# A change to a kernel

A Trainium2 kernel in raw Bass. Each change is traced through the code before it is run; then its result is given, and at the end why.

## The inputs

From the reference program:

~~~python
D_MODEL = 1024
BATCH = 1
SEQ = 256
DEPTH = 2
A_HEADS = 4
A_KEY_DIM = 128
A_VAL_DIM = 128
A_KEY_WIDTH = A_HEADS * A_KEY_DIM
A_WIDTH = A_HEADS * A_VAL_DIM
HGRN_CHUNK = 64
B_WIDTH = D_MODEL - A_WIDTH
B_BLOCKS = 8
B_BLOCK_DIM = B_WIDTH // B_BLOCKS
B_CONV = 4
RG_C = 8.0
C_HEADS = 16
C_HEAD_DIM = D_MODEL // C_HEADS
Q_BLOCK = 128
D_FF = 2816
FFN_CONV = 3
EPS = 1e-6
N_EVEN = (DEPTH + 1) // 2
N_ODD = DEPTH // 2
EVEN_SIZES = (A_KEY_WIDTH, A_KEY_WIDTH, A_WIDTH, A_WIDTH, B_WIDTH, B_WIDTH)
EVEN_IN = sum(EVEN_SIZES)
ODD_SIZES = (D_MODEL, D_MODEL, D_MODEL, C_HEADS)
ODD_IN = sum(ODD_SIZES)
N_MIXERS = 2
N_EVEN_2 = (DEPTH + 1) // 2
N_ODD_2 = DEPTH // 2
MLA_HEADS = 16
QK_NOPE = 64
QK_ROPE = 32
V_DIM = 64
Q_LORA = 384
KV_LORA = 256
MLA_IN = Q_LORA + KV_LORA + QK_ROPE
ROPE_THETA = 10000.0
NEG_INF = -1e30
S5_GROUP = 16
S5_GROUPS = D_MODEL // S5_GROUP
S5_STATE = 64
DT_MIN = 0.001
DT_MAX = 0.1
N_EXPERTS = 8
TOP_K = 2
D_FF_EXPERT = 3584
def setup_inputs(seed=0):
    out = dict(first_inputs(seed))
    for name, value in second_inputs(seed + 1).items():
        if name != "x":
            out[name + "_2"] = value
    return out
def setup_inputs(seed=0):
    import zlib
    import numpy as np
    out = dict(_drawn_inputs(seed))
    spreads = {}
    factors = {'hgrn_lb_logits': 4.924,
     'rg_ba': 8.0,
     'rg_bx': 8.0,
     'ffn_conv_b': 3.364,
     'mix_norm_2': 2.893,
     'mla_q_norm_2': 8.0,
     'mla_kv_norm_2': 5.224,
     's5_lambda_re_2': 64.0,
     's5_lambda_im_2': 26.824,
     's5_log_dt_2': 39.2,
     's5_b_re_2': 59.384,
     's5_b_im_2': 50.248,
     's5_c_re_2': 29.936,
     's5_c_im_2': 51.24,
     'ffn_norm_2': 3.825}
    for name, (base, spread) in spreads.items():
        noise = np.random.default_rng([zlib.crc32(name.encode()), seed]).standard_normal(out[name].shape)
        drawn = base * np.exp(spread * noise) if base else spread * noise
        out[name] = __import__('jax').numpy.asarray(drawn.astype(out[name].dtype))
    for name, factor in factors.items():
        out[name] = (out[name] * factor).astype(out[name].dtype)
    return out
~~~

## The kernel

This version passes the check below. Parts that the changes do not touch are left out, as marked.

~~~python
from contextlib import ExitStack
import numpy as np
import concourse.bass as bass
from concourse import mybir
P = 128
T = 256
D = 1024
KD = D // P
HEADS = 16
HD = D // HEADS
ROPE = 32
EPS = 1e-6
# ... lines 13 to 20 left out
EXPERTS = 8
FE = 3584
FE_TILES = FE // P
Q_LORA, KV_LORA = 384, 256
S5_TILES = 32
SLOTS = 4
SLOT = 6144
UNIT_TILES = 6
WORK = 4
HALF = SLOT // 2
HALVES = 7
SPREAD_AT, PLACE_AT, GATHER_AT = 2, 6, 10
CAP = 96
# ... lines 34 to 75 left out
FFN = {"ffn0": FF_TILES, "ffn1": FF_TILES, "ffn2": FF_TILES, "moe": EXPERTS * FE_TILES}
FT0, _t = {}, 0
for _name, _c in FFN.items():
    FT0[_name] = _t
# ... lines 80 to 122 left out
    def wait(self, n=None):
        self.eng.wait_ge(self.sem, self.n if n is None else n)
def build_program(nc, a):
    ctx = ExitStack()
    with ctx:
# ... lines 128 to 131 left out
        slots = [sb(f"slot{i}", [P, SLOT]) for i in range(SLOTS)]
# ... lines 133 to 145 left out
        wr = sb("wr", [P, KD, EXPERTS])
# ... lines 147 to 152 left out
        crowded = sb("crowded", [P, 1], mybir.dt.int32)
# ... lines 154 to 159 left out
        before = cst[:, CST["before"]:CST["before"] + P]
# ... lines 161 to 165 left out
        ps = ctx.enter_context(nc.psum_tensor("ps", [P, 8, 512], F32))
# ... lines 167 to 172 left out
        def y_sum(d):
            return ps[:, d // 5, d % 5 * CAP:d % 5 * CAP + CAP]
        def pair(f, k):
            return ps[:, 4 + f % 2 * 2 + k, 0:T]
# ... lines 177 to 187 left out
        sq_ready = sem("sq_ready")
        sum_ready = sem("sum_ready")
        rms_ready = sem("rms_ready")
        rstd_ready = sem("rstd_ready")
        tile_ready = sem("tile_ready")
        tile_taken = sem("tile_taken")
        up_ready = sem("up_ready")
        gate_init = sem("gate_init")
        gate_conv = sem("gate_conv")
        gate_act = sem("gate_act")
        val_init = sem("val_init")
        conv_step = sem("conv_step")
        hid_ready = sem("hid_ready")
        acc_ready = sem("acc_ready")
        mix_ready = sem("mix_ready")
        act_own, dve_own = sem("act_own"), sem("dve_own")
        hg = {n: sem("hg_" + n) for n in (
            "forget", "logf", "bcum", "decay", "exps", "gated", "vturned", "vtaken", "scores",
            "scopied", "masked", "kturned", "ktaken", "upd", "state", "out", "outtaken", "total",
            "root", "lbdiff", "lbexp")}
        rg = {n: sem("rg_" + n) for n in (
            "softplus", "rate", "conv", "product", "gates", "decay", "square", "root")}
        at = {n: sem("at_" + n) for n in (
            "flog", "fbias", "logsig", "c", "vtile", "vtaken", "scores", "max", "exp", "prob",
            "pturned", "eventaken", "oddtaken", "out", "posrow", "poscol", "reduced", "trig", "turned", "roped")}
        s5 = {n: sem("s5_" + n) for n in (
            "dt", "angle", "mag", "trig", "bbar", "bturned", "btaken", "steps", "turns", "phase", "sincos",
            "bu", "rotated", "turned", "sums", "state", "y", "ysum", "z")}
        rt = {n: sem("rt_" + n) for n in (
            "logits", "diff", "exp", "comb", "spread", "taken")}
        moe_loaded = [sem(f"moe_loaded{i}") for i in range(HALVES)]
        moe_free = sem("moe_free")
        mo = {n: sem("mo_" + n) for n in (
            "sel", "pos", "posm", "flag", "hturned", "htaken", "pick", "gathered", "xready", "place",
            "yetaken", "yturned", "yeready", "spread", "added", "weighted", "pturned")}
        out_turned, out_taken, out_stored = sem("out_turned"), sem("out_taken"), sem("out_stored")
        kh, lf, bc, eb, en, ed = (part(4 * i, 4) for i in range(6))
        qd, kd, ku, oo, rr = lf, en, ed, kh, bc
        st = part(24, 6)
        vt = vtok[0:CHUNK].rearrange("p a (b n) -> p (a b) n", n=P)
        kt = yT[0:CHUNK].rearrange("p a (b n) -> p (a b) n", n=P)
        sc = hT[0:CHUNK, 0:4].rearrange("p a n -> p (a n)")
        xc = part(30, 4).rearrange("p (a n) -> p a n", a=4)
        rm = part(34, 4).rearrange("p (a n) -> p a n", a=4)
        ra, gr_, gi_ = hT[:, 4:8], mixT[:, 4:8], sq[:, 4:8]
        gbuf, vbuf, hid = ([part(4 * k + i) for i in range(4)] for k in range(3))
        gnorm, vnorm = ([part(24 + 2 * k + i) for i in range(2)] for k in range(2))
        cum, fz, fa = (scr[0:HEADS, i * T:(i + 1) * T] for i in range(3))
        negc = scr[0:HEADS, 4 * T:4 * T + 3 * P]
        mraw = part(0, 6).rearrange("p (a n) -> p a n", a=6)
        mnorm = part(6, 5).rearrange("p (a n) -> p a n", a=5)
        qpe_raw = part(12, 4).rearrange("p (a n) -> p a n", a=4)
        kpe, cos, sin, ang, turns, red, mag_ = (part(16 + i) for i in range(7))
        posf = scr[0:1, 24 * T:25 * T]
        onesrow = scr[0:1, 25 * T:25 * T + P]
        tmp = part(30, 2).rearrange("p (a n) -> p a n", a=2)
        pbuf, pTs = ([scr[:, (at_ + 3 * i) * P:(at_ + 3 * i + 3) * P] for i in range(4)]
                     for at_ in (2 * 26, 2 * 32))
        fours = [part(4 * i, 4).rearrange("p (a n) -> p a n", a=4) for i in range(8)]
        sv = fours[0]
        ss, scs, sA, sB, sC, sD = zip(fours[1:7], (
            fours[7], proj[:, 16:20], mixT[:, 0:4], mixT[:, 4:8], proj[:, 8:12], proj[:, 12:16]))
        xg = [part(i, 3).rearrange("p (a n) -> p a n", a=KD) for i in (12, 29)]
        ye = part(18, 4)[0:CAP]
        pick = part(22)[:, 0:2 * CAP].rearrange("p (g n) -> p g n", g=2)
        weighted = part(17)[:, 0:2 * CAP].rearrange("p (g n) -> p g n", g=2)
        place = part(23)[0:CAP]
        ysum = part(26, 3).rearrange("p (a n) -> p a n", a=KD)
        posm = part(24)[:, 0:2 * 8].rearrange("p (g n) -> p g n", g=2)
        sel = part(25)[:, 0:2 * 8].rearrange("p (g n) -> p g n", g=2)
        s5p = part(34, 2).rearrange("p (a n) -> p a n", a=16)
        bexp = mixT[:].rearrange("p a n -> p (a n)").rearrange("p (r t c) -> p r t c", r=2, t=S5_TILES)
        bbar = proj[:, 8:16].rearrange("p a n -> p (a n)").rearrange("p (r t c) -> p r t c", r=2,
                                                                   t=S5_TILES)
        bT = vtok[:].rearrange("p r (q n) -> p r q n", n=P)
        cT = yT[:].rearrange("p a n -> p (a n)").rearrange("p (r q n) -> p r q n", r=2, q=KD)
        DT, LA, ANG, TRN, RED, MAG, SIN, ABS, COS, AR, AI, DEN, GR, GI, PHI, S1 = range(16)
        (LMAX, LD0, LD1, LD2, LSUM, LREC, LB, OML, SPA, SPE, SPL, SPM, SP4, SP8, LG0, LG1, MX0, MX1,
         IX0, IX1, CB0, CB1, GA, GB) = range(24)
        scale_of = {"fox": 1.0, "mla": float(np.float32((HD + ROPE) ** -0.5))}
# ... lines 268 to 273 stand in the diff
            sp.dma_start(proj[:, 0:8].rearrange("p a n -> p (a n)").rearrange(
                "p (g d) -> p g d", g=2), a["x"].rearrange("g p d -> p g d")).then_inc(x_loaded, 16)
            for dst, name in ((cst[:, :], "cst"), (vec[:, :], "vec"), (wf[:, :, :], "wf"),
                              (wr[:, :, :], "wr"), (rgw[:, :, :, :], "rgw"),
                              (pos_i[:, :], "positions")):
                sp.dma_start(dst, a[name]).then_inc(small_loaded, 16)
            for name in STREAM:
                sizes, u0, w = phase_units(name), UNIT0[name], a["w_" + name]
                def load(u, unit, name=name, sizes=sizes, w=w, u0=u0):
                    sp.wait_ge(slot_free, unit + u0 + 1)
                    sp.dma_start(slots[(u0 + u) % SLOTS][:, 0:sizes[u]],
                                 w[bass.ds(unit, 1), :, 0:sizes[u]].rearrange("o p n -> p (o n)")
                                 ).then_inc(slot_loaded[(u0 + u) % SLOTS], 16)
                fours = len(sizes) // SLOTS if name in FFN else 0
                if fours:
                    with sp.Fori(0, fours) as i:
                        for u in range(SLOTS):
                            load(u, i * SLOTS + u)
                for u in range(fours * SLOTS, len(sizes)):
                    load(u, u)
                if name == "ffn2":
                    sp.wait_ge(x_ready, 6 * KD)
# ... lines 296 to 312 stand in the diff
                    :, g * D:(g + 1) * D]).then_inc(out_stored, 16)
            sp.wait_ge(out_stored, 32)
        @block.gpsimd
        def _(pool):
            pool.memset(ones[:, :], 1.0).then_inc(cleared, 1)
            pool.memset(xbp[:, :, 0:3], 0.0).then_inc(cleared, 1)
            pool.wait_ge(hg["scopied"], 2)
            pool.affine_select(out=sc, in_=sc, pattern=[[0, 16], [1, CHUNK]], base=0,
                               channel_multiplier=-1, compare_op=ALU.is_ge, fill=0.0
                               ).then_inc(hg["masked"], 1)
            def phase(q):
                if q >= 2:
                    pool.wait_ge(s5["state"], q - 1)
                pool.wait_ge(s5["steps"], 4 * (q + 1))
                pool.tensor_scalar(ss[q % 2], sv, ROUND, -ROUND, ALU.add, ALU.add
                                   ).then_inc(s5["turns"], 1)
                pool.wait_ge(s5["turns"], q + 1)
                pool.tensor_tensor(sv, sv, ss[q % 2], ALU.subtract).then_inc(s5["phase"], 1)
            def difference(q):
                pool.wait_ge(s5["turned"], q + 1)
                pool.tensor_tensor(sC[q % 2], sC[q % 2], sD[q % 2], ALU.subtract
                                   ).then_inc(s5["sums"], 1)
            phase(0)
            for q in range(KD):
                difference(q)
                if q + 1 < KD:
                    phase(q + 1)
        @block.scalar
        def _(act):
            own = Order(act, act_own)
            def squares(name, src, ready, first, at_=0):
                for c in range(dict(NORMS)[name]):
                    act.wait_ge(ready, first + c + 1)
                    act.activation(sq[:, at_ + c], src[:, c], ACT.Square).then_inc(sq_ready, 1)
            def root(name):
                n = NORM_NO[name]
                act.wait_ge(sum_ready, n + 1)
                if n:
                    act.wait_ge(rstd_ready, n)
                act.activation(rms[:, :], sum_of(name), ACT.Sqrt, bias=EPS,
                               scale=1.0 / (P * dict(NORMS)[name])).then_inc(rms_ready, 1)
            def pre_norm(name):
                squares(name, xT, x_ready, (X_VERSION[name] - 1) * KD)
                root(name)
            def take(phase, i, dst, func=ACT.Copy, **kw):
                n = TILE0[phase] + i
                act.wait_ge(tile_ready, n + 1)
                src = ps[:, 2 + n % 2, 0:T] if phase == "s5_in" else work(n)
                act.activation(dst, src, func, **kw).then_inc(tile_taken, 1)
            def post_linear_norm(phase, name):
                for i in range(KD + 1):
                    if i < KD:
                        take(phase, i, yT[:, i])
                    if i:
                        act.wait_ge(tile_taken, TILE0[phase] + i)
                        act.activation(sq[:, i - 1], yT[:, i - 1], ACT.Square).then_inc(sq_ready, 1)
                root(name)
            def post_ffn_norm(no, name):
                for i in range(KD):
                    act.wait_ge(acc_ready, no * KD + i // 2 * 2 + 2)
                    act.activation(sq[:, i], acc(i), ACT.Square).then_inc(sq_ready, 1)
                root(name)
            def hgrn_rglru():
                for i in range(4):
                    take("even_in", i, proj[:, i], ACT.Silu)
                for i in range(4, 8):
                    take("even_in", i, proj[:, i], ACT.Sigmoid)
                for i in range(8, 12):
                    take("even_in", i, proj[:, i])
                for i in range(12, 16):
                    take("even_in", i, proj[:, i], ACT.Sigmoid)
                act.wait_ge(hg["forget"], 4)
                act.activation(lf, proj[:, 4:8].rearrange("p a n -> p (a n)"), ACT.Ln
                               ).then_inc(hg["logf"], 1)
                for i in range(16, 20):
                    take("even_in", i, xbp[:, i - 16, 3:3 + T])
                act.wait_ge(hg["bcum"], 4)
                act.activation(eb, bc, ACT.Exp).then_inc(hg["exps"], 1)
                act.activation(en, bc, ACT.Exp, scale=-1.0).then_inc(hg["exps"], 1)
                act.wait_ge(hg["decay"], 1)
# ... lines 393 to 476 left out
            def feed_forward(phase, conv):
                layer = {"ffn0": 0, "ffn1": 1}.get(phase, 0)
                def hidden(j, f, i):
                    n = f + FT0[phase]
                    if phase == "moe":
                        act.wait_ge(up_ready, 2 * n + 1)
                        act.activation(gbuf[j % 4], pair(j, 0), ACT.Silu).then_inc(gate_act, 1)
                        return
                    act.wait_ge(up_scaled, 2 * n + 1)
                    if not conv:
                        act.activation(gbuf[j % 4], gnorm[j % 2], ACT.Silu).then_inc(gate_act, 1)
                        return
                    bias = vec[:, bass.ds(VEC["ffn_conv_b"] + layer * 2 * FF_TILES + f, 1)]
                    tap = vec[:, bass.ds(VEC["ffn_conv_w"] + (layer * 3 + 2) * 2 * FF_TILES + f, 1)]
                    bias_v = vec[:, bass.ds(VEC["ffn_conv_b"] + (layer * 2 + 1) * FF_TILES + f, 1)]
                    tap_v = vec[:, bass.ds(
                        VEC["ffn_conv_w"] + ((layer * 3 + 2) * 2 + 1) * FF_TILES + f, 1)]
                    act.activation(gbuf[j % 4], gnorm[j % 2], ACT.Identity, bias=bias, scale=tap
                                   ).then_inc(gate_init, 1)
                    act.wait_ge(gate_conv, n + 1)
                    act.activation(gbuf[j % 4], gbuf[j % 4], ACT.Gelu_apprx_tanh
                                   ).then_inc(gate_act, 1)
                    act.wait_ge(up_scaled, 2 * n + 2)
                    act.activation(vbuf[j % 4], vnorm[j % 2], ACT.Identity, bias=bias_v,
                                   scale=tap_v).then_inc(val_init, 1)
                loops = (FFN[phase] - (4 if phase == "ffn2" else 0)) // 4
                with act.Fori(0, loops) as i:
                    for j in range(4):
                        hidden(j, i * 4 + j, i)
                for f in range(loops * 4, FFN[phase]):
                    hidden(f, f, 0)
                    if phase == "ffn2" and f in (FFN[phase] - 6, FFN[phase] - 5):
                        s5_parameters(f - (FFN[phase] - 6))
            def s5_parameters(k):
                if k == 0:
                    act.activation(s5p[:, DT], v("log_dt", 0, 32), ACT.Exp).then_inc(s5["dt"], 1)
                    return
                act.wait_ge(s5["angle"], 1)
                act.activation(s5p[:, MAG], s5p[:, LA], ACT.Exp).then_inc(s5["mag"], 1)
                act.activation(s5p[:, SIN], s5p[:, RED], ACT.Sin).then_inc(s5["trig"], 1)
                own.mark(act.activation(s5p[:, ABS], s5p[:, RED], ACT.Abs))
                own.wait()
                act.activation(s5p[:, COS], s5p[:, ABS], ACT.Sin, scale=-1.0,
                               bias=float(np.pi / 2)).then_inc(s5["trig"], 1)
            def mla():
                pre_norm("m0")
                for i in range(6):
                    take("mla_in", i, mraw[:, i])
                squares("mq", mraw, tile_taken, TILE0["mla_in"])
                squares("mkv", mraw[:, 3:5], tile_taken, TILE0["mla_in"] + 3, at_=3)
                root("mq")
                act.wait_ge(at["reduced"], 1)
                act.activation(sin, red, ACT.Sin).then_inc(at["trig"], 1)
                own.mark(act.activation(mag_, red, ACT.Abs))
                own.wait()
                act.activation(cos, mag_, ACT.Sin, scale=-1.0, bias=float(np.pi / 2)
                               ).then_inc(at["trig"], 1)
                root("mkv")
                for i in range(8):
                    take("mla_uq", i, proj[:, i])
                for i in range(8, 12):
                    take("mla_uq", i, qpe_raw[:, i - 8])
                for i in range(8):
                    take("mla_uk", i, proj[:, 8 + i])
                take_values(4)
                attention("mla")
                for i in range(KD):
                    take("mla_o", i, yT[:, i])
            def s5_mixer():
                pre_norm("m2")
                def steps(q):
                    if q:
                        act.wait_ge(s5["phase"], q)
                    for j in range(4):
                        act.activation(sv[:, j], time_row, ACT.Copy,
                                       scale=s5p[:, PHI, 4 * q + j:4 * q + j + 1]
                                       ).then_inc(s5["steps"], 1)
                def sincos(q):
                    act.wait_ge(s5["phase"], q + 1)
                    act.activation(ss[q % 2], sv, ACT.Sin, scale=TWO_PI_SAFE
                                   ).then_inc(s5["sincos"], 1)
                    own.mark(act.activation(scs[q % 2], sv, ACT.Abs))
                    own.wait()
                    act.activation(scs[q % 2], scs[q % 2], ACT.Sin, scale=-TWO_PI_SAFE,
                                   bias=float(np.pi / 2)).then_inc(s5["sincos"], 1)
                    act.wait_ge(s5["sincos"], 2 * q + 2)
                    if q + 1 < KD:
                        steps(q + 1)
                act.wait_ge(s5["angle"], 2)
                steps(0)
                for b in range(4):
                    act.wait_ge(s5["bturned"], b + 1)
                    act.activation(vtok[:, b // 2, (b % 2) * 512:(b % 2) * 512 + 512],
                                   ps[:, 4 + b, :], ACT.Copy).then_inc(s5["btaken"], 1)
                for q in range(KD):
                    take("s5_in", q, proj[:, q])
                    sincos(q)
                for q in range(KD):
                    act.wait_ge(s5["ysum"], q + 1)
                    act.activation(hT[:, q], sq[:, q], ACT.Gelu_apprx_tanh).then_inc(s5["z"], 1)
                for j in range(KD):
# ... lines 578 to 589 stand in the diff
                    for b in range(4):
                        act.wait_ge(rt["spread"], b + 1)
                        act.activation(mixT[:, 2 * b:2 * b + 2].rearrange("p a n -> p (a n)"),
                                       ps[:, b, :], ACT.Copy).then_inc(rt["taken"], 1)
                    feed_forward("moe", False)
                with act.Else():
                    experts_gathered()
            def router():
                pre_norm("m3")
                act.wait_ge(rt["diff"], 2)
                act.activation(tiny[:, GA:GA + 1, 0:2], tiny[:, GA:GA + 1, 0:2], ACT.Exp
                               ).then_inc(rt["exp"], 1)
                for b in range(4):
                    act.wait_ge(mo["hturned"], b + 1)
                    act.activation(vtok[:, b // 2, (b % 2) * 512:(b % 2) * 512 + 512],
                                   ps[:, 4 + b, :], ACT.Copy).then_inc(mo["htaken"], 1)
            act.wait_ge(small_loaded, 16 * 6)
            act.wait_ge(hg["lbdiff"], 3)
            act.activation(tiny[:, LD0:LD0 + 3, 0:4], tiny[:, LD0:LD0 + 3, 0:4], ACT.Exp
                           ).then_inc(hg["lbexp"], 1)
            own.mark(act.activation(tiny[:, SPA, 0:4], v("rg_lambda", 0, 4), ACT.Abs))
            own.wait()
            own.mark(act.activation(tiny[:, SPE, 0:4], tiny[:, SPA, 0:4], ACT.Exp, scale=-1.0))
            own.wait()
            act.activation(tiny[:, SPL, 0:4], tiny[:, SPE, 0:4], ACT.Ln, bias=1.0
                           ).then_inc(rg["softplus"], 1)
            pre_norm("n0")
            hgrn_rglru()
            post_linear_norm("even_out", "n1")
            pre_norm("n2")
            feed_forward("ffn0", True)
            post_ffn_norm(0, "n3")
            pre_norm("n4")
            fox()
            post_linear_norm("odd_out", "n5")
            pre_norm("n6")
            feed_forward("ffn1", True)
            post_ffn_norm(1, "n7")
            mla()
            pre_norm("m1")
            feed_forward("ffn2", False)
            s5_mixer()
            router()
            experts()
            pre_norm("mf")
            for b in range(4):
                act.wait_ge(out_turned, b + 1)
                act.activation(proj[:, 2 * b:2 * b + 2].rearrange("p a n -> p (a n)"), ps[:, b, :],
                               ACT.Copy).then_inc(out_taken, 1)
        @block.tensor
        def _(pe):
            def need(phase, u):
                n = UNIT0[phase] + u
                pe.wait_ge(slot_loaded[n % SLOTS], LOADED[n])
                return slots[n % SLOTS]
            def total(name, at_=0):
                tiles = dict(NORMS)[name]
                if NORM_NO[name]:
                    pe.wait_ge(rms_ready, NORM_NO[name])
                for c in range(tiles):
                    pe.wait_ge(sq_ready, SQ0[name] + max(c, 1) + 1)
                    m = pe.matmul(sum_of(name), ones[:, :], sq[:, at_ + c], start=c == 0,
                                  stop=c == tiles - 1, skip_group_check=True)
                m.then_inc(sum_ready, 1)
            def linear(phase, src, ready, first, some=None, ring=WORK, bank0=4):
                tiles, k = LINEAR[phase]
                per = UNIT_TILES if k == KD else tiles
                for i in some or range(tiles):
                    n = TILE0[phase] + i
                    if i % per == 0 or some:
                        w = need(phase, i // per)
                    if n >= ring:
                        pe.wait_ge(tile_taken, n - ring + 1)
                    for c in range(k):
                        if i == 0:
                            pe.wait_ge(ready, first + c + 1)
                        o = ((i % per) * k + c) * P
                        m = pe.matmul(ps[:, bank0 + n % ring, 0:T], w[:, o:o + P], src[:, c],
                                      start=c == 0, stop=c == k - 1, skip_group_check=True)
                    m.then_inc(tile_ready, 1)
# ... lines 670 to 672 left out
            def feed_forward(phase):
                n_ft = FFN[phase]
                def up(f, i):
                    u, half = f // FT_UNIT, f % FT_UNIT
                    n = UNIT0[phase] + u
                    w = slots[n % SLOTS]
                    if half == 0:
                        pe.wait_ge(slot_loaded[n % SLOTS], LOADED[n] + i * 16)
                    for k in range(2):
                        for c in range(KD):
                            o = ((k * FT_UNIT + half) * KD + c) * P
                            m = pe.matmul(pair(f, k), w[:, o:o + P], hT[:, c], start=c == 0,
                                          stop=c == KD - 1, skip_group_check=True)
                        m.then_inc(up_ready, 1)
                def down(f, i, first=False, last=False):
                    u, half = f // FT_UNIT, f % FT_UNIT
                    w = slots[(UNIT0[phase] + u) % SLOTS]
                    pe.wait_ge(hid_ready, i * 8 + (FT0[phase] + f + 1))
# ... lines 691 to 701 left out
                for c in range(KD):
                    pe.wait_ge(h_ready, H0[LATE[phase]] + c + 1)
                    for k in range(2):
                        o = (k * FT_UNIT * KD + c) * P
                        m = pe.matmul(pair(0, k), w[:, o:o + P], hT[:, c], start=c == 0,
                                      stop=c == KD - 1, skip_group_check=True)
                        if c == KD - 1:
                            m.then_inc(up_ready, 1)
# ... lines 710 to 713 left out
                with pe.Fori(0, loops) as i:
# ... lines 715 to 969 left out
            def half_slot(f, e):
                h = f % HALVES
                pe.wait_ge(moe_loaded[h], e * (16 * FE_TILES // HALVES) + 16 * (f // HALVES + 1))
                return slots[h // 2][:, h % 2 * HALF:(h % 2 + 1) * HALF]
            def experts_dense():
                for e in range(EXPERTS):
# ... lines 976 to 985 left out
                with pe.Fori(0, EXPERTS) as e:
                    def up(f):
                        w = half_slot(f, e)
                        for k in range(2):
                            for c in range(KD):
                                o = (k * KD + c) * P
                                m = pe.matmul(pair(f, k), w[:, o:o + P], hT[:, c], start=c == 0,
                                              stop=c == KD - 1, skip_group_check=True)
                            m.then_inc(up_ready, 1)
                    def down(f):
                        h = f % HALVES
                        pe.wait_ge(hid_ready, e * FE_TILES + (FT0["moe"] + f + 1))
                        for d in range(KD):
                            o = h % 2 * HALF + (2 * KD + d) * P
                            m = pe.matmul(acc(d), slots[h // 2][:, o:o + P], hid[f % 4],
                                          start=False, stop=False, skip_group_check=True)
                        m.then_inc(moe_free, 1)
                    up(0)
                    for f in range(FE_TILES):
                        if f + 1 < FE_TILES:
                            up(f + 1)
                        down(f)
                pe.wait_ge(moe_free, HALVES + EXPERTS * FE_TILES)
                pe.sem_inc(acc_ready, KD)
            def experts_gathered():
                def gather(e, bank0):
                    pe.wait_ge(mo["pick"], 2 * e + 2)
                    for b in range(2):
                        for k in range(4):
                            c = 4 * b + k
                            for g in range(2):
                                for s in range(0, P, STRIP):
                                    m = pe.matmul(ps[s:s + STRIP, bank0 + b, k * CAP:(k + 1) * CAP],
# ... lines 1019 to 1022 left out
                def turn_sums(e):
                    pe.wait_ge(mo["yetaken"], 2 * e + 2)
                    for d in range(KD):
                        m = pe.transpose(ps[0:CAP, 2 + d // 4, d % 4 * P:d % 4 * P + P], ysum[:, d],
# ... lines 1027 to 1029 left out
                def turn_place(e):
                    pe.wait_ge(mo["weighted"], 2 * e + 2)
                    pe.wait_ge(mo["added"], e * KD + 2)
                    for g in range(2):
                        m = pe.transpose(ps[0:CAP, 2, g * P:(g + 1) * P], weighted[:, g], ident)
# ... lines 1035 to 1043 left out
                def up(e, f):
# ... lines 1045 to 1047 left out
                    for k in range(2):
                        for c in range(KD):
                            for s in range(0, P, STRIP):
                                o = (k * KD + c) * P + s
                                m = pe.matmul(pair(f, k)[s:s + STRIP, 0:CAP],
                                              w[:, o:o + STRIP], xg[e % 2][:, c], start=c == 0,
                                              stop=c == KD - 1, skip_group_check=True)
                        m.then_inc(up_ready, 1)
                def down(e, f):
                    h = f % HALVES
                    pe.wait_ge(hid_ready, e * FE_TILES + FT0["moe"] + f + 1)
                    if f == 0 and e:
                        pe.wait_ge(mo["yetaken"], 2 * e)
                    for d in range(KD):
                        for s in range(0, P, STRIP):
                            o = h % 2 * HALF + (2 * KD + d) * P + s
                            m = pe.matmul(y_sum(d)[s:s + STRIP], slots[h // 2][:, o:o + STRIP],
                                          hid[f % 4][:, 0:CAP], start=f == 0 and d % 5 == 0,
                                          stop=f == FE_TILES - 1, skip_group_check=True)
                    m.then_inc(moe_free, 1)
                gather(0, 4)
                up(0, 0)
                for e in range(EXPERTS):
                    for f in range(FE_TILES):
                        if f + 1 < FE_TILES:
                            up(e, f + 1)
                        elif e + 1 < EXPERTS:
# ... lines 1075 to 1082 left out
                        if f == GATHER_AT and e + 1 < EXPERTS:
# ... lines 1084 to 1086 left out
                turn_sums(EXPERTS - 1)
                for d in range(KD):
                    spread(EXPERTS - 1, d)
            def experts():
                pe.sem_inc(moe_free, HALVES)
                pe.wait_ge(rt["comb"], 2)
                pe.wait_ge(mo["flag"], 1)
                pe.wait_ge(mo["posm"], 2)
                pe.wait_ge(mo["htaken"], 4)
                with pe.If(pe.value_load(crowded[0:1, 0:1], min_val=0, max_val=1) == 1):
                    experts_dense()
                with pe.Else():
# ... lines 1099 to 1137 left out
        def _(dve):
# ... lines 1139 to 1296 left out
            def feed_forward(phase, conv):
# ... lines 1298 to 1300 left out
                def taps(k, f, half):
                    return vec[:, bass.ds(
# ... lines 1303 to 1312 left out
                def hidden(j, f, cb):
                    n, g, u = f + FT0[phase], gbuf[j % 4], vbuf[j % 4]
                    if cb is None:
                        for half, scaled in enumerate((gnorm, vnorm)):
                            dve.wait_ge(up_ready, 2 * n + half + 1)
                            dve.tensor_tensor(scaled[j % 2], pair(j, half), rstd[:, :], ALU.mult
# ... lines 1319 to 1325 left out
                    elif cb is not None:
                        dve.wait_ge(up_ready, 2 * n + 2)
                        dve.tensor_tensor(u, pair(j, 1), cb, ALU.mult).then_inc(conv_step, 1)
                        dve.wait_ge(conv_step, n - FT0["moe"] + (3 * FT0["ffn2"] + 1))
# ... lines 1330 to 1332 left out
                    dve.wait_ge(gate_act, n + 1)
                    dve.tensor_tensor(hid[j % 4], g, u, ALU.mult).then_inc(hid_ready, 1)
                if phase == "moe":
                    with dve.Fori(0, EXPERTS) as e:
                        with dve.Fori(0, FE_TILES // 4) as i:
                            for j in range(4):
                                hidden(j, e * FE_TILES + i * 4 + j,
                                       mixT[:, bass.ds(e, 1), :].rearrange("p o n -> p (o n)"))
# ... lines 1341 to 1346 left out
                with dve.Fori(0, loops) as i:
# ... lines 1348 to 1482 left out
            def router():
# ... lines 1484 to 1514 left out
                dve.tensor_scalar(crowded[:, :], tiny[:, LMAX, 0:1], float(CAP), None, ALU.is_gt
                                  ).then_inc(mo["flag"], 1)
# ... lines 1517 to 1524 left out
            def experts_gathered():
                count = cst[:, CST["time"] + T // 2:CST["time"] + T // 2 + CAP]
# ... lines 1527 to 1530 left out
                def take_input(e, bank0):
                    for b in range(2):
                        dve.wait_ge(mo["gathered"], 2 * e + b + 1)
                        dve.tensor_copy(xg[e % 2][:, 4 * b:4 * b + 4],
                                        ps[:, bank0 + b, 0:4 * CAP].rearrange(
# ... lines 1536 to 1541 left out
                def hidden(e, f):
                    n = e * FE_TILES + FT0["moe"] + f
                    dve.wait_ge(up_ready, 2 * n + 2)
                    dve.wait_ge(gate_act, n + 1)
                    dve.tensor_tensor(hid[f % 4][:, 0:CAP], gbuf[f % 4][:, 0:CAP],
                                      pair(f, 1)[:, 0:CAP], ALU.mult).then_inc(hid_ready, 1)
                def take_sums(e):
                    dve.wait_ge(moe_free, HALVES + (e + 1) * FE_TILES)
                    for d, n in ((0, 5), (5, 3)):
                        dve.tensor_copy(ysum[:, d:d + n], ps[:, d // 5, 0:n * CAP].rearrange(
                            "p (a n) -> p a n", a=n)).then_inc(mo["yetaken"], 1)
                def take_turned(e):
                    for b in range(2):
                        dve.wait_ge(mo["yturned"], 2 * e + b + 1)
                        dve.tensor_copy(ye[:, b * 512:(b + 1) * 512], ps[0:CAP, 2 + b, :]
# ... lines 1557 to 1563 left out
                for e in range(EXPERTS):
                    for f in range(FE_TILES):
# ... lines 1566 to 1571 left out
                        if f == PLACE_AT - 2:
# ... lines 1573 to 1575 left out
                            if e + 1 < EXPERTS:
                                dve.wait_ge(mo["gathered"], 2 * e + 2)
                                picks(e + 1)
                        if f == PLACE_AT:
                            dve.wait_ge(mo["pturned"], e + 1)
                            dve.tensor_copy(place, ps[0:CAP, 2, 0:T]).then_inc(mo["place"], 1)
                        if f == GATHER_AT and e + 1 < EXPERTS:
                            take_input(e + 1, 2)
                    take_sums(e)
                take_turned(EXPERTS - 1)
                for d in range(KD):
                    add(EXPERTS - 1, d)
                dve.wait_ge(mo["added"], 2 + EXPERTS * KD)
                dve.sem_inc(x_ready, KD)
            def experts():
                dve.sem_inc(mo["added"], 2)
                with dve.If(dve.value_load(crowded[0:1, 0:1], min_val=0, max_val=1) == 1):
                    dve.wait_ge(rt["taken"], 4)
                    feed_forward("moe", False)
                    add_accumulated(3)
                with dve.Else():
# ... lines 1597 to 1640 left out
            dve.wait_ge(mo["flag"], 1)
# ... lines 1642 to 1662 left out
def layouts(i):
# ... lines 1664 to 1691 left out
    w = np.empty((EXPERTS, FE_TILES, P, 3, KD, P), np.float32)
    for k, name in enumerate(("moe_w_gate_2", "moe_w_up_2")):
        w[:, :, :, k] = i[name][0].reshape(EXPERTS, KD, P, FE_TILES, P).transpose(0, 3, 2, 1, 4)
    w[:, :, :, 2] = i["moe_w_down_2"][0].reshape(EXPERTS, FE_TILES, P, KD, P)
    f["w_moe"] = w.reshape(EXPERTS * FE_TILES, P, HALF)
    f["wr"] = i["moe_w_router_2"][0].reshape(KD, P, EXPERTS).transpose(1, 0, 2)
# ... lines 1698 to 1754 left out
~~~

## The check

Each version is built for the chip and then run in the instruction-level simulator with its race detector on. The run must end, and the outputs must be finite and agree with the reference within bounds. A version can fail by a data race, a semaphore race, a deadlock, NaN or inf, wrong values, a read of memory that it has not written, or a refusal by the build. The simulator fills memory that was never written with NaN and refuses most reads of bytes that still belong to an earlier tile.

## Change 1, to the kernel above

~~~diff
--- before.py
+++ after.py
@@ -268,6 +268,10 @@
         at0 = {"fox": 0, "mla": HEADS}
         mix_at = {"fox": KD, "mla": 2 * KD}
         mix0 = {"even_out": 0, "odd_out": KD, "mla_o": 2 * KD}
+        def half_of(h):
+            return slots[h // 2][:, h % 2 * HALF:(h % 2 + 1) * HALF]
+        def w_half(unit):
+            return a["w_moe"][bass.ds(unit, 1)].rearrange("o p n -> p (o n)")
         block = ctx.enter_context(nc.Block())
         @block.sync
         def _(sp):
@@ -296,17 +300,22 @@
                     sp.dma_start(cT, a["s5_cT"]).then_inc(s5_loaded, 16)
                     sp.dma_start(bexp, a["s5_b"]).then_inc(s5_loaded, 16)
             def load_half(h, unit):
-                sp.dma_start(slots[h // 2][:, h % 2 * HALF:(h % 2 + 1) * HALF],
-                             a["w_moe"][bass.ds(unit, 1)].rearrange("o p n -> p (o n)")
-                             ).then_inc(moe_loaded[h], 16)
+                sp.dma_start(half_of(h), w_half(unit)).then_inc(moe_loaded[h], 16)
             for h in range(HALVES):
                 sp.wait_ge(slot_free, SLOTS + max(n for n in range(len(LOADED))
                                                   if n % SLOTS == h // 2) + 1)
                 load_half(h, h)
-            with sp.Fori(1, EXPERTS * FE_TILES // HALVES) as i:
-                for h in range(HALVES):
-                    sp.wait_ge(moe_free, i * HALVES + h + 1)
-                    load_half(h, i * HALVES + h)
+            sp.wait_ge(mo["flag"], 1)
+            with sp.If(sp.value_load(crowded[0:1, 0:1], min_val=0, max_val=1) == 1):
+                with sp.Fori(1, EXPERTS * FE_TILES // HALVES) as i:
+                    for h in range(HALVES):
+                        sp.wait_ge(moe_free, i * HALVES + h + 1)
+                        load_half(h, i * HALVES + h)
+            with sp.Else():
+                with sp.Fori(1, EXPERTS * FE_TILES // HALVES) as i:
+                    for h in range(0, HALVES, 2):
+                        sp.wait_ge(moe_free, i * HALVES + h + 1)
+                        load_half(h, i * HALVES + h)
             for g in range(2):
                 sp.wait_ge(out_taken, 2 * (g + 1))
                 sp.dma_start(a["out"][g], proj[:, 0:8].rearrange("p a n -> p (a n)")[
@@ -578,12 +587,22 @@
                     take("s5_glu", 2 * j, mixT[:, j])
                     take("s5_glu", 2 * j + 1, sq[:, j], ACT.Sigmoid)
             def experts_gathered():
-                with act.Fori(0, EXPERTS * FE_TILES // 4) as i:
-                    for j in range(4):
-                        n = i * 4 + (FT0["moe"] + j)
-                        act.wait_ge(up_ready, 2 * n + 1)
-                        act.activation(gbuf[j][:, 0:CAP], pair(j, 0)[:, 0:CAP], ACT.Silu
-                                       ).then_inc(gate_act, 1)
+                def activate(i, h):
+                    act.wait_ge(up_ready, 2 * (i * HALVES + (FT0["moe"] + h)) + 1)
+                    act.activation(gbuf[h % 4][:, 0:CAP], pair(h % 4, 0)[:, 0:CAP], ACT.Silu
+                                   ).then_inc(gate_act, 1)
+                def load(i, h):
+                    act.wait_ge(moe_free, i * HALVES + (HALVES + h + 1))
+                    act.dma_start(half_of(h), w_half(i * HALVES + (HALVES + h))
+                                  ).then_inc(moe_loaded[h], 16)
+                activate(0, 0)
+                with act.Fori(0, EXPERTS * FE_TILES // HALVES - 1) as i:
+                    for h in range(HALVES):
+                        activate(i, h + 1)
+                        if h % 2:
+                            load(i, h)
+                for h in range(1, HALVES):
+                    activate(EXPERTS * FE_TILES // HALVES - 1, h)
             def experts():
                 act.wait_ge(mo["flag"], 1)
                 with act.If(act.value_load(crowded[0:1, 0:1], min_val=0, max_val=1) == 1):
~~~

### Trace

1. Inventory, in the order of the diff.
   - Hunk 1 adds `half_of(h)` (the slot half, 3072 columns) and `w_half(unit)` (a view of `w_moe` in DRAM).
   - Hunk 2 rewrites `load_half` with the two helpers. It adds a wait on `mo["flag"]`, a load of `crowded` on the sync engine and an If/Else. In the If arm sync loads all seven halves; in the Else arm it loads halves 0, 2, 4, 6.
   - Hunk 3 replaces the ScalarE loop of `experts_gathered`. `activate(i, h)` touches `up_ready`, `pair` banks 4 and 6, `gbuf[0..3]` and `gate_act`. `load(i, h)` touches `moe_free`, odd halves and `moe_loaded[h]`.

2. Helpers. `half_of` is the old destination expression unchanged. `w_half(unit)` is the old source with `bass.ds(unit, 1)`. `w_moe` has 224 units of width HALF = 3072, so shapes agree. The highest unit in the sync loop is 31*7+6 = 223. ScalarE's last load is i = 30, h = 5: 30*7+12 = 222. Units 7 to 223 are covered once: even h by sync, odd h by ScalarE for i = 0..30. Coverage is complete.

3. Is `crowded` written before sync reads it? VectorE writes it with `dve.tensor_scalar(crowded[:, :], ...).then_inc(mo["flag"], 1)`, and sync has `sp.wait_ge(mo["flag"], 1)` just before `value_load`. The first seven halves are issued before that wait, so the prologue cannot starve on it. Every engine branches on the same value. Closed by the flag wait.

4. Can the ScalarE loads overwrite a half still in use? `load(0, 1)` waits `moe_free >= 0*7 + 7+1+1 = 9`. PE adds HALVES = 7 first, then one per `down`, so 9 means `down` of tiles 0 and 1 is done. The up weights of tile 1 were read earlier on PE, whose matmuls complete in program order. Unit 8 then goes to half 1. Middle: i = 15, h = 3 waits 105+11 = 116 = 7+109, that is tiles 0..108 done; tile 108 = 15*7+3. Correct. Last: i = 30, h = 5 waits 210+13 = 223 = 7+216, tile 215 = 30*7+5. Correct.

5. Do two issuers on `moe_loaded[1]` mix increments? Sync issues the first 16. ScalarE issues the next only after `moe_free` shows tile 1 consumed, which needed `moe_loaded[1] >= 16`. Each later load is gated the same way, so a partial count from two DMAs in flight cannot meet a wait. Per expert the count is 16*28/7 = 64, matching `half_slot`. No semaphore race here.

6. Can ScalarE waiting for a load block the chain? Order is activate tile h+1, then load after `down(h)`. PE issues `up(h+1)` before `down(h)`, and `down(h)` needs `hid_ready` of tile h, which needs `gate_act` of tile h, already issued. PE's next need is `up(h+2)` after `down(h)`; its gate activation follows the load's issue. For h = 1, `up(8)` needs the load issued after `activate(0, 2)`, well before. No cycle appears. Across experts, lines 1075 to 1082 are left out, so their exact order cannot be confirmed.

7. Counts of activations: 1 + 31*7 + 6 = 224, so `gate_act` ends at the same total. `up_ready` threshold is `2*(FT0 + 7i + h) + 1`, correct for global tile t = 7i+h. Numbers of waits are right; the buffers remain.

8. Buffers. The old code used j with t = 4i+j, so j equals t mod 4. The new code uses `gbuf[h % 4]` and `pair(h % 4, 0)` with t = 7i+h. PE writes `pair(f, k)`, bank 4 + f%2*2 + k, with f the tile in the expert; VectorE reads `gbuf[f % 4]`. Since 28 is divisible by 4, those follow t mod 2 and t mod 4. First trips: i = 0, h = 0..7 gives t = h, all correct, including (0, 7): t = 7, gbuf[3], bank 6.

9. Trip i = 1. `activate(1, 1)` is t = 8. PE wrote its gate into `pair(8, 0)` = bank 4. ScalarE reads `pair(1, 0)` = bank 6 and writes `gbuf[1]`. VectorE, released by `gate_act`, reads `gbuf[8 % 4]` = `gbuf[0]`, the gate of tile 4. The value is stale and finite. Nothing re-aligns until 7i is divisible by 4: i = 1, 2, 3 mod 4 are off, and odd i also picks the wrong bank.

10. Does the wrong bank also break ordering? PE runs `up(8)`, `down(7)`, `up(9)`, `down(8)`. `up(9)` writes bank 6. Before it, PE has waited only for `hid_ready` of tile 7, which implies the gate activation of tile 7, not of tile 8. The half needed by tile 9 is h = 2, which sync loads after `down(2)`; that says nothing about ScalarE at tile 8. So ScalarE's read of bank 6 for tile 8, released by the first `up_ready` of tile 8, is unordered with PE's write of bank 6 for tile 9. In the aligned layout bank 6 for tile 9 is protected by tile 7's `hid_ready`; here that protection covers the wrong reader. The Trainium skill's PSUM page says a TensorE write and a ScalarE read on one bank and quadrant at once is a collision that hardware does not arbitrate. Lines 1045 to 1047 at the head of `up` are left out; the verdict assumes no ScalarE wait there.

11. A second unordered pair, in SBUF. At i = 3, `activate(3, 2)` is t = 23 and writes `gbuf[2]`. VectorE reads `gbuf[22 % 4]` = `gbuf[2]` for t = 22. ScalarE's wait at t = 23 is `up_ready` for tile 23, and PE issues `up(23)` before `down(22)`, so VectorE's product for tile 22 need not be finished. Nothing printed orders this write after that read.

12. The last tiles: i = 31, 7*31 = 217, 217 mod 4 = 1, so `activate(31, 1..6)` uses shifted buffers too. The fault recurs throughout all experts.

13. Weighing. The load split, flag read and semaphore counts hold. The rotation by h instead of the global tile fails from tile 8 on. It makes gates wrong whenever the gathered branch runs, and leaves the bank 6 access of ScalarE unordered with PE's next write. With the race detector active, that conflict arises inside expert 0, before outputs are compared; wrong values would be the result if the detector stayed silent. The forecast is a data race first, wrong values as the runner-up.

Verdict before the run: it fails with a data race (chance of passing: 3 in 100).

### Result

The version failed with a data race.

~~~text
PsumBankConflict: PSUM bank conflict (core 0): PE WRITE(ps) and the earlier Activation READ(ps) both use PSUM bank 6, partitions 0-31, and nothing orders them: the earlier instruction is Activation instruction #617 and engine PE is only synchronized with Activation instructions through #616.
Prior Instruction I-1837 : ACT Activation wait:S[up_ready]>=R[Activation_tmp_1834] out=[dt.float32@scr_set+256:[[9728, 128], [1, 96]]] in=[dt.float32@ps_set+3072:[[4096, 128], [1, 96]], 0, 1, 0] func=ActivationFunctionType.Silu  update:S[gate_act]++1
Current Instruction I-6706 :  PE Matmult wait:S[moe_loaded2]>=32 out=[dt.float32@ps_set+3072:[[4096, 64], [1, 96]]] in=[dt.float32@scr_set+3072:[[9728, 128], [1, 96]], dt.float32@slot1_set:[[6144, 128], [1, 64]]] start_tensor_calc=True stop_tensor_calc=False tile_size=(128, 64) tile_position=(0, 0) 
~~~

## Trying a fix

Steps 9 and 10 found this: Activation #617 (I-1837) is `activate(1, 1)`, tile 8, reading bank 6 (3072/512) and writing `gbuf[1]` (`scr_set+256`). PE's I-6706, waiting `moe_loaded2` >= 32, starts tile 9 there. Buffers need the tile's own index, so a trip must span 28 tiles.

~~~diff
--- before.py
+++ after.py
@@ -588,20 +588,23 @@
                     take("s5_glu", 2 * j + 1, sq[:, j], ACT.Sigmoid)
             def experts_gathered():
-                def activate(i, h):
-                    act.wait_ge(up_ready, 2 * (i * HALVES + (FT0["moe"] + h)) + 1)
-                    act.activation(gbuf[h % 4][:, 0:CAP], pair(h % 4, 0)[:, 0:CAP], ACT.Silu
+                def activate(e, f):
+                    act.wait_ge(up_ready, 2 * (e * FE_TILES + (FT0["moe"] + f)) + 1)
+                    act.activation(gbuf[f % 4][:, 0:CAP], pair(f % 4, 0)[:, 0:CAP], ACT.Silu
                                    ).then_inc(gate_act, 1)
-                def load(i, h):
-                    act.wait_ge(moe_free, i * HALVES + (HALVES + h + 1))
-                    act.dma_start(half_of(h), w_half(i * HALVES + (HALVES + h))
+                def load(e, f):
+                    h = f % HALVES
+                    act.wait_ge(moe_free, e * FE_TILES + (HALVES + f + 1))
+                    act.dma_start(half_of(h), w_half(e * FE_TILES + (HALVES + f))
                                   ).then_inc(moe_loaded[h], 16)
                 activate(0, 0)
-                with act.Fori(0, EXPERTS * FE_TILES // HALVES - 1) as i:
-                    for h in range(HALVES):
-                        activate(i, h + 1)
-                        if h % 2:
-                            load(i, h)
-                for h in range(1, HALVES):
-                    activate(EXPERTS * FE_TILES // HALVES - 1, h)
+                with act.Fori(0, EXPERTS - 1) as e:
+                    for f in range(FE_TILES):
+                        activate(e, f + 1)
+                        if f % HALVES % 2:
+                            load(e, f)
+                for f in range(FE_TILES - 1):
+                    activate(EXPERTS - 1, f + 1)
+                    if f % HALVES % 2 and f < FE_TILES - HALVES:
+                        load(EXPERTS - 1, f)
             def experts():
                 act.wait_ge(mo["flag"], 1)
~~~

A trip of 28 tiles is divisible by 4 and by 7, so buffers, banks and halves all follow the tile PE and VectorE use. Activations total 1 + 7*28 + 27 = 224; loads total 7*12 + 9 = 93, the last being unit 222. Each load still waits for its half's `down`. The remaining risks are the longer unrolled body, the left-out order at expert boundaries, and a fault hidden behind the first; passing is likely. Chance of passing: 86 in 100.

The patched version passed the check.

The pass confirms that gate activations now follow the tile PE and VectorE use, and that the left-out order at expert boundaries ends in the simulator; the patched version was not run on a chip. It cures the fault without an added wait and keeps the load split, giving up only the shorter loop body. The try's "must span 28 tiles" is too strong: 28 is the smallest common multiple of 4 and 7, and 56 also divides 224.

## Why change 1 failed

The code's own rotation decides: a ring index must equal the tile's index modulo the ring, and 7 is not a multiple of 4. Before the change `j` was the tile modulo 4, so tile 7's product freed the bank for tile 9. A chip would be harmed: VectorE multiplies tile 8 by tile 4's gate, and nothing keeps the PSUM collision of step 10 from occurring (not run).

The trace in hindsight. Steps 8 to 10 decided it. Step 3's "Every engine branches on the same value" is false: the printed gpsimd block has no branch, so four of five engines do; nothing rests on it. Step 10's assumption about left-out lines 1045 to 1047 is settled: the checker finds no order from the activation to PE's write. Step 6 left lines 1075 to 1082 open; the patched version, with the same split of loads, ended in the simulator. Step 11's second fault, tile 23 overwriting `gbuf[2]` under tile 22's product, follows from the code but was not reported; the patched version lacks it, since tile 23 writes `gbuf[3]`.

To carry over. When a loop is re-blocked from one trip length to another, check that each buffer and bank index taken modulo the ring size still equals the index the other engines use, starting with the second trip.
